# A change to a kernel

A Trainium2 kernel in Tile. Each change is traced through the code before it is run; then its result is given, and at the end why.

## The inputs

From the reference program:

~~~python
D_MODEL = 2048
BATCH = 1
SEQ = 512
DEPTH = 1
CHUNK = 64
Q_BLOCK = 128
D_SSM = D_MODEL // 2
SSD_HEADDIM = 64
SSD_HEADS = D_SSM // SSD_HEADDIM
SSD_GROUPS = 2
SSD_STATE = 128
SSD_CONV = 4
SSD_CONV_DIM = D_SSM + 2 * SSD_GROUPS * SSD_STATE
MLA_V = 128
MLA_HEADS = (D_MODEL - D_SSM) // MLA_V
MLA_NOPE = 128
MLA_ROPE = 64
MLA_Q_RANK = 512
MLA_KV_RANK = 256
ROPE_THETA = 10000.0
D_IN_PROJ = D_SSM + SSD_CONV_DIM + SSD_HEADS + MLA_Q_RANK + MLA_KV_RANK + MLA_ROPE
D_FF = 5632
FFN_CONV = 3
PLE_DIM = 256
NORM_EPS = 1e-6
kernel_name = "hybrid_ssd_mla_convffn_ple_block"
~~~

The reference program's inputs, by name, type and shape:

~~~text
x: float32 [1, 512, 2048]
p: float32 [1, 1, 512, 256]
positions: int32 [1, 512]
mix_norm_w: float32 [1, 2048]
w_in: float32 [1, 2048, 3408]
conv_w: float32 [1, 4, 1536]
conv_b: float32 [1, 1536]
dt_bias: float32 [1, 16]
a_log: float32 [1, 16]
d_skip: float32 [1, 16]
ssd_norm_w: float32 [1, 1024]
q_a_norm_w: float32 [1, 512]
w_q_b: float32 [1, 512, 1536]
kv_a_norm_w: float32 [1, 256]
w_kv_b: float32 [1, 256, 2048]
w_out: float32 [1, 2048, 2048]
ffn_norm_w: float32 [1, 2048]
w_ffn_up: float32 [1, 2048, 11264]
ffn_conv_w: float32 [1, 3, 11264]
ffn_conv_b: float32 [1, 11264]
w_ffn_down: float32 [1, 5632, 2048]
ple_norm_w: float32 [1, 2048]
w_ple_gate: float32 [1, 2048, 2048]
b_ple_gate: float32 [1, 2048]
w_ple_proj: float32 [1, 256, 2048]
ple_post_norm_w: float32 [1, 2048]
final_norm_w: float32 [2048]
~~~

## The kernel

This version passes the check below. Parts that the changes do not touch are left out, as marked.

~~~python
import math
from contextlib import ExitStack
import concourse.bass as bass
import concourse.tile as tile
from concourse import mybir
from concourse._compat import with_exitstack
F32 = mybir.dt.float32
F32R = mybir.dt.float32r
F16 = mybir.dt.float16
BF16 = mybir.dt.bfloat16
F8 = mybir.dt.float8e4
I32 = mybir.dt.int32
AF = mybir.ActivationFunctionType
ALU = mybir.AluOpType
AX = mybir.AxisListType
P = 128
S = 512
NT = S // P
DM = 2048
KT = DM // P
D_SSM = 1024
NH = 16
HD = 64
CH = 64
NST = 128
QR = 512
KVR = 256
MH = 8
NOPE = 128
ROPE = 64
VD = 128
DFF = 5632
PLE = 256
EPS = 1e-6
SCALE = 1.0 / math.sqrt(NOPE + ROPE)
BIG = 3.0e38
EXPO = 0x7F800000
XMAX = 45.26
PI = 3.1415925
RND = 12582912.0
# ... lines 41 to 46 left out
_LAYOUT = [
# ... lines 48 to 53 left out
_OFF = {}
# ... lines 55 to 58 left out
NCONST = _o
NEARLY = 128 + 16 + 4
@with_exitstack
def block_kernel(ctx, tc, ins, out, dbg=None, stop=None):
    nc = tc.nc
    PS = bass.MemoryType.PSUM
# ... lines 65 to 68 left out
    cpool = ctx.enter_context(tc.tile_pool(name="cpool", bufs=1))
    small = ctx.enter_context(tc.tile_pool(name="small", bufs=1))
    wpool = ctx.enter_context(tc.tile_pool(name="wpool", bufs=1))
    spool = ctx.enter_context(tc.tile_pool(name="spool", bufs=57))
    dpool = ctx.enter_context(tc.tile_pool(name="dpool", bufs=1, space=bass.MemoryType.DRAM))
    ph1, php = ctx.enter_context(ExitStack()), ctx.enter_context(ExitStack())
    banks = [php.enter_context(tc.tile_pool(name="psum", bufs=8, space=PS))]
    cnt = [0]
    def nm(s):
        cnt[0] += 1
        return f"{s}_{cnt[0]}"
    def slot(name, dt=F32, shape=(512,)):
        return spool.tile([P, *shape], dt, tag="s", name=nm(name))
    def bank(name):
        return banks[0].tile([P, 512], F32, tag="ps", name=nm(name))
    def tiny(name, w=4, bufs=6):
        return small.tile([P, w], F32, tag=f"t{w}_{bufs}", name=nm(name), bufs=bufs)
    def D(name, ap):
        if dbg is not None:
            dbg(nc, name, ap)
    cst = cpool.tile([P, NCONST], F32, name="cst")
    nc.scalar.dma_start(cst[:, :NEARLY], consts[:, :NEARLY])
    def C(name, a=0, b=None):
        o, w = _OFF[name]
        return cst[:, o + a:o + (w if b is None else b)]
    ident = C("ident")
    onesr = cpool.tile([P, P], F32R, name="onesr")
    nc.vector.memset(onesr.bitcast(F32), 1.0)
    ones = onesr.bitcast(F32)
    def shaped(t, shape):
        if len(shape) == 2:
            return t[:, :shape[0] * shape[1]].rearrange("p (a b) -> p a b", a=shape[0])
        return t[:, :shape[0]]
    def wload(src, shape):
        raw = wpool.tile([P, 1024], F32, tag="raw", name=nm("raw"), bufs=6)
        v = shaped(raw, shape)
        nc.sync.dma_start(v, src)
        return v
    def wparts(shape):
        hi = wpool.tile([P, 1024], F32R, tag="hi", name=nm("whi"), bufs=3)
        lo = wpool.tile([P, 1024], F32R, tag="lo", name=nm("wlo"), bufs=3)
        return shaped(hi, shape), shaped(lo, shape)
    def wsplit(src, shape):
        raw = wload(src, shape)
        hi, lo = wparts(shape)
        nc.scalar.copy(hi, raw)
        nc.vector.tensor_tensor(lo, raw, hi.bitcast(F32), ALU.subtract)
        return hi, lo
    def wunit(w, k0, nk, c0, ncol):
        return wsplit(w[k0 * P:(k0 + nk) * P, c0:c0 + ncol].rearrange("(k p) c -> p k c", p=P),
                      (nk, ncol))
    class Stream:
        def __init__(self, specs):
            self.specs, self.i = specs, 0
            self.nxt = wunit(*specs[0])
        def get(self):
            cur = self.nxt
            self.i += 1
            self.nxt = wunit(*self.specs[self.i]) if self.i < len(self.specs) else None
            return cur
    def acc3(ps, a, b, first, last):
        nc.tensor.matmul(ps, a[0], b[0], start=first, stop=False)
        nc.tensor.matmul(ps, a[0], b[1], start=False, stop=False)
        nc.tensor.matmul(ps, a[1], b[0], start=False, stop=last)
    def cols(w, k, m):
        return w[0][:, k, m * P:(m + 1) * P], w[1][:, k, m * P:(m + 1) * P]
    def split(src, name, new=None):
        hi = (new or slot)(name + "h", F32R)
        lo = (new or slot)(name + "l", F32R)
        nc.scalar.copy(hi, src)
        nc.vector.tensor_tensor(lo, src, hi.bitcast(F32), ALU.subtract)
        return hi, lo
    def split_gain(src, g, name):
        hi = slot(name + "h", F32R)
        lo = slot(name + "l", F32R)
        nc.scalar.activation(hi, src, AF.Copy, scale=g)
        nc.vector.scalar_tensor_tensor(lo, src, g, hi.bitcast(F32), ALU.mult, ALU.subtract)
        return hi, lo
    class SumSq:
        def __init__(self, name):
            self.name, self.n, self.acc, self.last = name, 0, None, None
        def add(self, src, apart=False):
            sq = slot(self.name + "sq")
            nc.scalar.activation(sq, src, AF.Square)
            if self.n == 0:
                self.acc = sq
            elif apart:
                self.last = sq
            else:
                nc.gpsimd.tensor_tensor(self.acc, self.acc, sq, ALU.add)
            self.n += 1
        def tok(self, dim):
            ps = bank(self.name + "ss")
            for t in range(NT):
                vs = [self.acc] if self.last is None else [self.acc, self.last]
                for i, v in enumerate(vs):
                    nc.tensor.matmul(ps[:, t:t + 1], v[:, t * P:(t + 1) * P], ones[:, 0:1],
                                     start=i == 0, stop=i == len(vs) - 1)
            ms = tiny("ms")
            nc.vector.tensor_scalar(ms, ps[:, :NT], 1.0 / dim, EPS, ALU.mult, ALU.add)
            self.rt = tiny("rt")
            nc.gpsimd.tensor_tensor(self.rt, ms, C("mhalf"), ALU.pow)
            return self.rt
        def diag(self):
            hi = small.tile([P, NT], F32R, tag="rth", name=nm("rth"), bufs=2)
            lo = tiny("rtl")
            nc.vector.tensor_copy(hi, self.rt)
            nc.vector.tensor_tensor(lo, self.rt, hi.bitcast(F32), ALU.subtract)
            self.dg = []
            for v in (hi.bitcast(F32), lo):
                d = slot("dg", F32R)
                nc.vector.tensor_tensor(d.rearrange("p (t q) -> p t q", t=NT),
                                        ident.unsqueeze(1).to_broadcast([P, NT, P]),
                                        v.unsqueeze(2).to_broadcast([P, NT, P]), ALU.mult)
                self.dg.append(d)
        def bcast(self):
            pb = bank(self.name + "bc")
            for i in range(2):
                nc.tensor.matmul(pb, onesr, self.dg[i], start=i == 0, stop=i == 1)
            rb = slot(self.name + "rb")
            nc.scalar.copy(rb, pb)
            return rb
    onesb = cpool.tile([P, P], BF16, name="onesb")
    nc.vector.memset(onesb, 1.0)
    junk = cpool.tile([P, 1024], F8, name="junk")
    ncol = [0]
    def scale_sum(st16, *more):
        if len(banks) == 1:
            b, o = bank("tot"), 0
        else:
            b, o = banks[1], ncol[0]
            ncol[0] += 1 + len(more)
        for i, v in enumerate((st16, *more)):
            nc.tensor.matmul(b[:, o + i:o + i + 1], onesb, v, start=True, stop=True)
        return [b[:, o + i:o + i + 1] for i in range(1 + len(more))]
    def scale_of(tot, f):
        t = small.tile([P, 1], F32, tag="sct", name=nm("sct"), bufs=4)
        p = small.tile([P, 1], F32, tag="scp", name=nm("scp"), bufs=12)
        q = small.tile([P, 1], F32, tag="scq", name=nm("scq"), bufs=8)
        nc.vector.tensor_scalar(t, tot, f, 1e-30, ALU.mult, ALU.max)
        nc.vector.tensor_scalar(p.bitcast(I32), t.bitcast(I32), EXPO, None, ALU.bitwise_and)
        nc.vector.tensor_scalar(q.bitcast(I32), t.bitcast(I32), EXPO, EXPO, ALU.bitwise_and, ALU.bitwise_xor)
        return p, q
    def stat16(st):
        s16 = small.tile([P, 1], BF16, tag="st16", name=nm("st16"), bufs=4)
        with nc.allow_low_precision("a bound, used for a power of two"):
            nc.vector.reduce_sum(s16, st, AX.X)
        return s16
    def pair16(src, q, new=None):
        w = src.shape[1]
        t = slot("h16", F16, (2, 512))
        nc.scalar.activation(t[:, 0], src, AF.Copy, scale=q)
        nc.vector.scalar_tensor_tensor(t[:, 1], src, q, t[:, 0], ALU.mult, ALU.subtract)
        return t[:, 0], t[:, 1]
    def drive(main, filler):
        debt = 0.0
        for wait in main:
            debt += wait
            while debt > 0.0 and filler is not None:
                d = next(filler, None)
                if d is None:
                    filler = None
                else:
                    debt -= d
    xd = dpool.tile([KT, P, S], F32, name="xd")
    ext = ph1.enter_context(tc.tile_pool(name="ext1", bufs=1))
    def eslot(name, dt=F32):
        return ext.tile([P, 512], dt, tag="e", name=nm(name), bufs=8)
# ... lines 237 to 247 left out
    def prep_x(kt):
        if kt == 0:
            xr[0] = shaped(wpool.tile([P, 1024], F32, tag="raw", name=nm("raw"), bufs=6), (NT, 256))
            for i in range(2):
                nc.sync.dma_start(xr[0][:, :, i * P:(i + 1) * P],
                                  x[:, i * P:(i + 1) * P].rearrange("(t p) f -> p t f", p=P))
        elif kt % 2 == 0:
            xr[0] = wload(x[:, kt * P:(kt + 2) * P].rearrange("(t p) f -> p t f", p=P), (NT, 256))
        pt = bank("xt")
# ... lines 257 to 263 left out
    def prep_w(kt):
        raw = wload(w_in[kt * P:(kt + 1) * P, 2560:3408], (848,))
        hi, lo = wparts((848,))
        for a, b, o in (((0, 256, 16), (256, 832, 16)) if kt == 0 else ((0, 832, 16),)) + ((832, 848, -832),):
            nc.scalar.copy(hi[:, a:b], raw[:, a + o:b + o])
            nc.vector.tensor_tensor(lo[:, a:b], raw[:, a + o:b + o], hi[:, a:b].bitcast(F32), ALU.subtract)
        wA.append((hi, lo))
# ... lines 271 to 331 left out
    xs = ext.tile([P, 8, S], F32, tag="big", name="xs", bufs=1)
# ... lines 333 to 399 left out
    def rotate(dst, src, rows, co, si):
        tmp = slot("rt")
        for b0 in range(0, rows, 64):
            nc.vector.tensor_tensor(tmp[b0:b0 + 32], src[b0 + 32:b0 + 64], si[b0 + 32:b0 + 64], ALU.mult)
            nc.vector.tensor_tensor(tmp[b0 + 32:b0 + 64], src[b0:b0 + 32], si[b0:b0 + 32], ALU.mult)
        nc.vector.tensor_tensor(dst[:rows], src[:rows], co[:rows], ALU.mult)
        nc.vector.tensor_tensor(dst[:rows], dst[:rows], tmp[:rows], ALU.add)
    A = {}
# ... lines 408 to 430 left out
    def mla_split():
        A["kg"] = [split_gain(kva[j], C("kvag", j, j + 1), "kg") for j in range(2)]
        yield 0.0
        A["qg"] = [split_gain(qa[j], C("qag", j, j + 1), "qg") for j in range(4)]
        yield 3.0
# ... lines 436 to 441 left out
    dtt = small.tile([P, 4, 64], F32, name="dtt")
    cda = small.tile([P, 8, 16], F32, name="cda")
    dtt = small.tile([P, NT, 64], F32, name="dtt")
    cda = small.tile([P, NT, 16], F32, name="cda")
    adh = small.tile([P, NT, 16], F32R, name="adh")
    adl = small.tile([P, NT, 16], F32, name="adl")
    strictr = cpool.tile([P, P], F32R, name="strictr")
# ... lines 449 to 462 left out
    def h3(t, h=8):
        return t.rearrange("p (h d) -> p h d", h=h)
    def ssd_group(g):
        G = {}
# ... lines 467 to 469 left out
        def seg_a(q):
# ... lines 471 to 492 left out
            bt = v["bt"] = small.tile([P, P], F32, tag="bt", name=nm("bt"), bufs=2)
            nc.scalar.copy(bt, pb[:, :P])
            cbm = v["cbm"] = small.tile([P, P], F32, tag="cbm", name=nm("cbm"), bufs=2)
# ... lines 496 to 618 left out
    def mla_pair(hp):
# ... lines 620 to 702 left out
        def transposes(i):
            for kb in range(NT):
# ... lines 705 to 713 left out
                else:
                    pf = small.tile([P, P], F32, tag="pf", name=nm("pf"), bufs=2)
                    nc.scalar.copy(pf, pt[:, cs])
                    pt_parts[i, kb] = pf
        def values(i):
# ... lines 719 to 729 left out
            if j == 0:
                ym[0] = ext.tile([P, 8, S], F32R, tag="big", name="ymh", bufs=1)
# ... lines 732 to 754 left out
                             u == 1 and k == 3)
                if u == 1:
                    for m in range(2):
                        j = cu * 2 + m
                        if xT[j] is None:
                            xT[j] = slot("xT")
                            nc.sync.dma_start(xT[j], xd[j])
                        nc.vector.tensor_tensor(xT[j], ps[m], xT[j], ALU.add)
                        done(j)
                yield 5.2
    def w_out_specs(half):
        return [(w_out, half * 8 + u * 4, 4, cu * 256, 256) for cu in range(8) for u in range(2)]
    pnd = dpool.tile([NT, 4, P, 512], F32, name="pnd")
    prs = small.tile([P, NT], F32, name="prs")
    class Proj:
        def __init__(self):
            praw = wload(p.rearrange("(t p) f -> p t f", p=P), (NT, 256))
            self.pp = []
            for k in range(2):
                pt = bank("ppt")
                for t in range(NT):
                    nc.tensor.transpose(pt[:, t * P:(t + 1) * P], praw[:, t, k * P:(k + 1) * P], ident)
                self.pp.append(split(pt, "pT"))
            self.raw, self.w = [], []
        def load(self, nb):
            self.raw.append(wload(w_proj[:, nb * 512:(nb + 1) * 512].rearrange("(k p) c -> p k c", p=P), (2, 512)))
        def split(self, nb):
            hi, lo = wparts((2, 512))
            nc.scalar.copy(hi, self.raw[nb])
            nc.vector.tensor_tensor(lo, self.raw[nb], hi.bitcast(F32), ALU.subtract)
            self.w.append((hi, lo))
        def mm(self, nb, *ts):
            w = self.w[nb]
            for t in ts:
                a = slice(t * P, (t + 1) * P)
                ps = bank("pp")
                for k in range(2):
                    acc3(ps, (self.pp[k][0][:, a], self.pp[k][1][:, a]), (w[0][:, k], w[1][:, k]),
                         k == 0, k == 1)
                pr = slot("prj")
                nc.scalar.copy(pr, ps)
                nc.gpsimd.dma_start(pnd[t, nb], pr)
    pss = small.tile([P, NT, 4], F32, name="pss")
    pload = {}
    def proj_load(t, nb, new):
        pload[t, nb] = new("prj")
        nc.sync.dma_start(pload[t, nb], pnd[t, nb])
    def proj_square(t, nb):
        nc.scalar.activation(junk[:, :512], pload[t, nb], AF.Square, accum_out=pss[:, t, nb:nb + 1], saturate=False)
    def proj_norm():
        ms = tiny("ms")
        nc.vector.reduce_sum(ms, pss, AX.X)
        nc.vector.tensor_scalar(ms, ms, 1.0 / DM, EPS, ALU.mult, ALU.add)
        nc.gpsimd.tensor_tensor(prs, ms, C("mhalf"), ALU.pow)
    def chain(*gens):
        for g in gens:
            yield from g
    def mla():
        for hp in range(4):
            yield from mla_pair(hp)
    main = mla()
    gn = gate_norm(1)
    next(gn)
    next(main)
    next(gn)
    next(main)
    next(gn)
    fill = w_out_gen(0, Stream(w_out_specs(0)), lambda j: None)
    drive(main, fill)
    for _ in fill:
        pass
    n1 = SumSq("n1")
    xg = [None] * KT
    def gain_hi(j):
        xg[j] = slot("xgh", F32R), slot("xgl", F32R)
        nc.scalar.activation(xg[j][0], xT[j], AF.Copy, scale=C("pleg", j, j + 1))
        n2.add(xT[j])
    def gain_lo(j):
        nc.vector.scalar_tensor_tensor(xg[j][1], xT[j], C("pleg", j, j + 1), xg[j][0].bitcast(F32),
                                       ALU.mult, ALU.subtract)
    NCK = DFF // 512
    class Scaled:
        def __init__(self, specs):
            self.specs, self.loaded, self.seen, self.summed, self.parted, self.done = specs, 0, 0, 0, 0, 0
            self.raw, self.sum, self.parts, self.p, self.q = {}, {}, {}, {}, {}
            self.st, self.st16, self.st16old, self.tot = {}, {}, {}, {}
            self.size = {}
            for sp in specs:
                self.size[sp[5]] = self.size.get(sp[5], 0) + 1
        def load(self, upto):
            while self.loaded < min(upto, len(self.specs)):
                i = self.loaded
                w, k0, nk, c0, ncol, g, blocks = self.specs[i]
                if i and i % 7 == 0:
                    r = ext2.tile([P, 1024], F32, tag="raw", name=nm("raw"), bufs=1)
                else:
                    r = wpool.tile([P, 1024], F32, tag="raw", name=nm("raw"), bufs=6)
                self.raw[i] = r
                nc.sync.dma_start(shaped(r, (nk, ncol)),
                                  w[k0 * P:(k0 + nk) * P, c0:c0 + ncol].rearrange("(k p) c -> p k c", p=P))
                self.loaded += 1
        def look(self, upto):
            while self.seen < min(upto, self.loaded):
                i = self.seen
                g = self.specs[i][5]
                if g not in self.st:
                    self.st[g] = [small.tile([P, 4], F32, tag="wst", name=nm("wst"), bufs=4), 0]
                st = self.st[g]
                nc.scalar.activation(junk, self.raw[i], AF.Abs, accum_out=st[0][:, st[1]:st[1] + 1],
                                     saturate=False)
                st[1] += 1
                self.seen += 1
        def stat(self):
            for g in [g for g, st in self.st.items() if st[1] == self.size[g]]:
                st, n = self.st.pop(g)
                self.st16[g] = stat16(st[:, :n])
        def early(self):
            self.st16old.update(self.st16)
            self.st16 = {}
        def total(self):
            if self.st16old:
                self.tot.update(zip(self.st16old, scale_sum(*self.st16old.values())))
                self.st16old = {}
        def scale(self):
            for g in list(self.tot):
                self.p[g], self.q[g] = scale_of(self.tot.pop(g), 2.0 ** -13)
        def sums(self, upto):
            while self.summed < min(upto, self.loaded):
                i = self.summed
                if self.specs[i][6]:
                    r = self.raw[i].rearrange("p (a b c) -> p a b c", a=2, b=4)
                    t = self.sum[i] = ext2.tile([P, 4, 2, P], F32, tag="sum", name=nm("sum"), bufs=3)
                    e = nc.gpsimd.tensor_tensor
                    e(t[:, 0], r[:, :, 0], r[:, :, 2], ALU.add)
                    e(t[:, 1], t[:, 0], r[:, :, 1], ALU.subtract)
                    e(t[:, 2], r[:, :, 1], r[:, :, 0], ALU.subtract)
                    e(t[:, 3], r[:, :, 3], t[:, 1], ALU.subtract)
                self.summed += 1
        def two(self, src, q, tag):
            n = 1
            for d in src.shape[1:]:
                n *= d
            t = wpool.tile([P, 2, n], F16, tag=tag, name=nm("w16"), bufs=3)
            v = [t[:, i] if len(src.shape) == 2 else t[:, i].rearrange("p (a b) -> p a b", a=src.shape[1])
                 for i in range(2)]
            nc.scalar.activation(v[0], src, AF.Copy, scale=q)
            nc.vector.scalar_tensor_tensor(v[1], src, q, v[0], ALU.mult, ALU.subtract)
            return t
        def split(self, upto):
            while self.parted < min(upto, len(self.specs)) and self.specs[self.parted][5] in self.q:
                i = self.parted
                r, q = self.raw.pop(i), self.q[self.specs[i][5]]
                if self.specs[i][6]:
                    a = self.two(r.rearrange("p (a b) -> p a b", a=2)[:, :, P:], q, "hi")
                    b = self.two(self.sum.pop(i).rearrange("p s a b -> p (s a b)"), q, "lo")
                    self.parts[i] = (a.rearrange("p s (a b c) -> p s a b c", a=2, b=3),
                                     b.rearrange("p s (i a c) -> p s a i c", i=4, a=2))
                else:
                    self.parts[i] = self.two(r, q, "hi")
                self.parted += 1
        def step(self):
            i = self.done
            self.early()
            self.stat()
            for f in first.pop(i, []):
                f()
            self.split(i + 3)
            self.load(i + 10)
            if i:
                self.look(i + 9)
            self.sums(i + 5)
            for f in agenda.pop(i, []):
                f()
            self.done += 1
            return self.parts.pop(i), self.specs[i][5]
        def mid(self):
            self.total()
            self.scale()
    first, agenda = {}, {}
    def plan(d, k, f):
        d.setdefault(fw.done + k - 1, []).append(f)
    PLAIN = 4
    def up_specs(c, gi):
        h, part = gi // 2, gi % 2
        return [(w_up, u * 4, 4, part * DFF + c * 512 + h * 256, 256, ("u", c, gi), c > 0 or gi >= PLAIN)
                for u in range(4)]
    def down_specs(c, cu):
        return [(w_down, c * 4, 4, cu * 256, 256, ("d", c, cu // 2), False)]
    work = []
    for c in range(NCK):
        for gi in range(4):
            work.append(("u", c, gi))
            d = (c - 2, 3) if gi == 0 else (c - 1, gi - 1)
            if d[0] >= 0:
                work.append(("d", *d))
    work += [("d", NCK - 2, 3)] + [("d", NCK - 1, i) for i in range(4)]
    fspecs = []
    for kind, c, i in work:
        if kind == "u":
            fspecs += up_specs(c, i)
        else:
            fspecs += down_specs(c, 2 * i) + down_specs(c, 2 * i + 1)
    fw = Scaled(fspecs)
    gst = tiny("gst", 1, 1)
    nc.vector.tensor_reduce(gst, C("ffng"), AX.X, ALU.max, apply_absolute_value=True)
    gp, gq = scale_of(scale_sum(stat16(gst))[0], 4 * XMAX * 2.0 ** -13)
    gs = small.tile([P, KT], F32, name="gs")
    nc.vector.tensor_scalar(gs, C("ffng"), gq, None, ALU.mult)
    cup = small.tile([P, 1], F32, name="cup")
    nc.vector.tensor_scalar(cup, gp, 0.25, None, ALU.mult)
    proj = None
    n = 0
    for _ in w_out_gen(1, Stream(w_out_specs(1)), lambda j: n1.add(xT[j], j == KT - 1)):
        n += 1
        if n == 2:
            proj = Proj()
        elif n == 6:
            fw.load(3)
        elif n in (8, 9, 10):
            fw.look(n - 7)
        elif n == 11:
            proj.load(0)
            proj.split(0)
        elif n == 13:
            fw.load(4)
            fw.look(4)
            fw.stat()
        elif n == 15:
            fw.st16old, fw.st16 = fw.st16, {}
            fw.mid()
            proj.load(1)
    D("x1", xT[5])
    xz, x0, x1, x3, x2 = {}, {}, {}, {}, {}
    lo_, hi_ = slice(0, 256), slice(256, 512)
    def two_parts(t, a, src, b):
        nc.scalar.copy(t[:, 0, a], src[:, b])
        nc.vector.tensor_tensor(t[:, 1, a], src[:, b], t[:, 0, a], ALU.subtract)
    def prep_norm(j):
        xz[j] = slot("z")
        nc.vector.scalar_tensor_tensor(xz[j], xT[j], gs[:, j:j + 1], rb1, ALU.mult, ALU.mult)
    def prep_a(j):
        if j + 2 < KT:
            prep_norm(j + 2)
        t = (x0, x1)[j % 2][j // 2] = slot("x16", F16, (2, 512))
        two_parts(t, slice(0, 512), xz[j], slice(0, 512))
    def prep_sums(kp):
        z0, z1 = xz[2 * kp], xz[2 * kp + 1]
        e = nc.gpsimd.tensor_tensor
        e(z0[:, lo_], z0[:, hi_], z0[:, lo_], ALU.subtract)
        e(z0[:, hi_], z1[:, hi_], z0[:, hi_], ALU.subtract)
        e(z1[:, hi_], z1[:, hi_], z0[:, lo_], ALU.subtract)
        e(z1[:, lo_], z1[:, hi_], z1[:, lo_], ALU.subtract)
    def prep_b(kp):
        x3[kp] = slot("x16", F16, (2, 512))
        two_parts(x3[kp], slice(0, 512), xz.pop(2 * kp), slice(0, 512))
        if kp % 2 == 0:
            x2[kp] = slot("x16", F16, (2, 512))
        two_parts(x2[kp // 2 * 2], (lo_, hi_)[kp % 2], xz[2 * kp + 1], hi_)
    def prep_c(kp):
        two_parts(x0[kp], hi_, xz.pop(2 * kp + 1), lo_)
    def blocks(kp):
        def v(t, c):
            return t[:, 0, c], t[:, 1, c]
        return (v(x0[kp], lo_), v(x1[kp], lo_), v(x1[kp], hi_), v(x3[kp], lo_),
                v(x2[kp // 2 * 2], (lo_, hi_)[kp % 2]), v(x3[kp], hi_), v(x0[kp], hi_))
    feed = ctx.enter_context(ExitStack())
    feed.enter_context(tc.manual_schedule())
    ph1.close()
    ph2 = ctx.enter_context(ExitStack())
    ext2 = ph2.enter_context(tc.tile_pool(name="ext2", bufs=1))
    proj.load(2)
    proj.mm(0, 0, 1)
    proj.split(1)
    proj.load(3)
    n1.tok(DM)
    n1.diag()
    proj.mm(0, 2, 3)
    proj.split(2)
    rb1 = n1.bcast()
    fw.load(5)
    prep_norm(0)
    prep_norm(1)
    for t in range(NT):
        prep_a(t)
        proj.mm(1, t)
    proj.split(3)
    fw.load(6)
    for t in range(NT):
        prep_a(4 + t)
        proj.mm(2, t)
    fw.split(1)
    fw.load(8)
    for t in range(NT):
        proj.mm(3, t)
    php.close()
    banks[0] = ctx.enter_context(tc.tile_pool(name="psum2", bufs=7, space=PS))
    psumt = ctx.enter_context(tc.tile_pool(name="psumt", bufs=1, space=PS))
    banks.append(psumt.tile([P, 512], F32, name="tots"))
    def fslot(name, dt=F32):
        return ext2.tile([P, 512], dt, tag="f", name=nm(name), bufs=3)
    def blocks_mm(q, parts, u):
        a, b = parts
        for p in range(2):
            b11, b21, b22, t1, t2, t3, t4 = blocks(u * 2 + p)
            a11, a22, a12 = [(a[:, 0, p, i], a[:, 1, p, i]) for i in range(3)]
            B = [(b[:, 0, p, i], b[:, 1, p, i]) for i in range(4)]
            for bank_, half, wt, xx in (
                    (0, 0, a12, b21), (0, 1, B[1], t2), (1, 0, a11, b11), (1, 1, a22, t4),
                    (2, 0, B[0], t1), (2, 1, B[3], b22), (3, 0, B[2], t3)):
                ps = q[bank_][:, half * 256:half * 256 + 256]
                st0, sp0 = u == 0 and p == 0, u == 3 and p == 1
                for i, (wi, xi) in enumerate(((0, 0), (0, 1), (1, 0))):
                    nc.tensor.matmul(ps, wt[wi], xx[xi], start=st0 and i == 0 and half == 0,
                                     stop=sp0 and i == 2, skip_group_check=True)
            if p == 0:
                fw.mid()
    def plain_mm(q, parts, u):
        w = parts.rearrange("p s (k c) -> p s k c", c=256)
        for k in range(4):
            x = (x0, x1)[k % 2][u * 2 + k // 2]
            for m in range(2):
                acc3(q[m], cols((w[:, 0], w[:, 1]), k, m), (x[:, 0], x[:, 1]), u + k == 0, u + k == 6)
            if k == 1:
                fw.mid()
    def blocks_out(q, e):
        p1, u2 = e[:, 0], e[:, 4]
        tt = nc.vector.tensor_tensor
        def halves(t):
            return t.rearrange("p (a b) -> p a b", a=2)
        tt(e[:, 2::2], halves(q[0]), p1.unsqueeze(1).to_broadcast([P, 2, 256]), ALU.add)
        tt(e[:, 3], q[2][:, :256], u2, ALU.add)
        tt(e[:, 1], q[3][:, :256], u2, ALU.add)
        tt(e[:, 0], e[:, 1], q[1][:, 256:], ALU.subtract)
        tt(e[:, 1:4:2], halves(q[2]), e[:, 1:4:2], ALU.add)
    squares = [(t, nb) for t in range(NT) for nb in range(4)]
    class Up:
        def __init__(self, c):
            self.c, self.gv, self.gate, self.parts = c, [None] * 4, [None] * 2, []
            self.st = small.tile([P, 4], F32, tag="gst", name=nm("gst"), bufs=2)
        def group(self, gi):
            h, part = gi // 2, gi % 2
            plain = self.c == 0 and gi < PLAIN
            q = [bank("pu") for _ in range(2 if plain else 4)]
            for u in range(4):
                n = gi * 4 + u
                if self.c == 0:
                    if n == 2:
                        for kp in (7, 0, 1, 2, 3, 4, 5, 6):
                            plan(agenda, 1, lambda kp=kp: prep_sums(kp))
                    if n == 0:
                        for j in range(8, 12):
                            plan(agenda, 1, lambda j=j: (prep_a(j), fw.look(j - 3)))
                    if n == 1:
                        plan(first, 1, fw.early)
                        for j in range(12, 16):
                            plan(agenda, 1, lambda j=j: prep_a(j))
                    if 8 <= n < 12:
                        plan(agenda, 1, lambda kp=n * 2 - 16: (prep_b(kp), prep_b(kp + 1)))
                if 15 <= self.c * 16 + n < 19:
                    plan(agenda, 1, lambda kp=(self.c * 16 + n - 15) * 2: (prep_c(kp), prep_c(kp + 1)))
                parts, g = fw.step()
                (plain_mm if plain else blocks_mm)(q, parts, u)
            t = part * 44 + self.c * 4 + h * 2
            taps, o = [], []
            e = None if plain else ext2.tile([P, 5, 256], F32, tag="e", name=nm("e"), bufs=2)
            us = q if plain else [e.rearrange("p a b -> p (a b)")[:, m * 512:m * 512 + 512] for m in range(2)]
            final = self.c == NCK - 1 and gi == 3
            def out():
                taps.append(small.tile([P, 6], F32, tag="taps", name=nm("taps"), bufs=3))
                nc.vector.tensor_scalar(taps[0], C("fcw", t * 3, t * 3 + 6), fw.p[g], cup, ALU.mult, ALU.mult)
                if not plain:
                    blocks_out(q, e)
            def tap(d, m):
                nc.vector.scalar_tensor_tensor(o[m][:, d:], us[m][:, :S - d], taps[0][:, m * 3 + 2 - d:m * 3 + 3 - d],
                                               o[m][:, d:], ALU.mult, ALU.add)
            def conv0():
                for m in range(2):
                    o.append((fslot if part else slot)("o"))
                    nc.scalar.activation(o[m], us[m], AF.Identity, scale=taps[0][:, m * 3 + 2:m * 3 + 3],
                                         bias=C("fcb", t + m, t + m + 1))
            def conv1():
                for m in range(2):
                    tap(1, m)
                    if plain or final:
                        tap(2, m)
            def conv2():
                for m in range(2):
                    if not plain and not final:
                        nc.scalar.activation(us[m], us[m], AF.Copy, scale=taps[0][:, m * 3:m * 3 + 1])
            def conv3():
                for m in range(2):
                    if not plain and not final:
                        nc.gpsimd.tensor_tensor(o[m][:, 2:], o[m][:, 2:], us[m][:, :S - 2], ALU.add)
                    if part:
                        (nc.vector if final else nc.gpsimd).tensor_tensor(self.gate[m], self.gate[m], o[m], ALU.mult)
            def done():
                for m in range(2):
                    if part == 0:
                        nc.scalar.activation(o[m], o[m], AF.Silu)
                    else:
                        i = h * 2 + m
                        self.gv[i] = self.gate[m]
                        nc.scalar.activation(junk[:, :512], self.gv[i], AF.Abs, accum_out=self.st[:, i:i + 1],
                                             saturate=False)
                if part == 0:
                    self.gate = o
            if not plain:
                plan(first, 1, lambda: nc.scalar.copy(e[:, 0], q[1][:, :256]))
            w = ((1, 1, 2, 2, 2, 2) if final else (1, 1, 2, 3, 3, 4) if plain else
                 (1, 2, 3, 4, 5, 6) if self.c == 0 else (1, 2, 3, 4, 5, 6))
            for k, f in zip(w, (out, conv0, conv1, conv2, conv3, done)):
                plan(first if f is out and (self.c, gi) == (1, 0) else agenda, k, f)
            if squares and self.c > 1:
                t_nb = squares.pop(0)
                plan(agenda, 2, lambda: proj_load(*t_nb, fslot))
                plan(agenda, 4, lambda: proj_square(*t_nb))
                if not squares:
                    plan(agenda, 4, proj_norm)
            if gi == 3:
                a, b, c = (3, 4, 4) if final else (7, 8, 8) if self.c == 0 else (7, 9, 10)
                plan(first, a, self.stat)
                plan(agenda, b, lambda: self.pair(0))
                plan(agenda, c, lambda: self.pair(2))
        def stat(self):
            fw.st16old[self] = stat16(self.st)
        def pair(self, a):
            self.parts += [pair16(v, fw.q[self]) for v in self.gv[a:a + 2]]
    n2 = SumSq("n2")
    def ffn_down(up, cu, inv):
        w, g = fw.step()
        w = w.rearrange("p s (k c) -> p s k c", c=256)
        if cu % 2 == 0:
            inv = small.tile([P, 1], F32, tag="inv", name=nm("inv"), bufs=3)
            nc.vector.tensor_scalar(inv, fw.p[g], fw.p[up], 0.25, ALU.mult, ALU.mult)
        pss = [bank("pn"), bank("pn")]
        for m in range(2):
            for k in range(4):
                acc3(pss[m], cols((w[:, 0], w[:, 1]), k, m), up.parts[k], k == 0, k == 3)
            if m == 0:
                fw.mid()
        for m in range(2):
            j = cu * 2 + m
            nc.vector.scalar_tensor_tensor(xT[j], pss[m], inv, xT[j], ALU.mult, ALU.add)
            if up.c == NCK - 1:
                plan(agenda, 1, lambda j=j: gain_hi(j))
                plan(agenda, 2, lambda j=j: gain_lo(j))
        return inv
    ups = {}
    for kind, c, i in work:
        if kind == "u":
            if i == 0:
                ups[c] = Up(c)
            ups[c].group(i)
        else:
            if c == NCK - 1 and i == 3:
                st = Stream([(w_gate, u * 2, 2, nb * 512, 512) for nb in range(4) for u in range(8)])
            inv = ffn_down(ups[c], 2 * i, None)
            ffn_down(ups[c], 2 * i + 1, inv)
    for k in sorted(agenda):
        for f in agenda.pop(k):
            f()
    D("x2", xT[5])
    feed.close()
    ph2.close()
    ext3 = ctx.enter_context(tc.tile_pool(name="ext3", bufs=1))
    bcs = []
    for name in ("ple_post_norm_w", "b_ple_gate", "final_norm_w"):
        b = ext3.tile([P, DM], F32, name=name)
        nc.sync.dma_start(b, ins[name][0:1, :].to_broadcast([P, DM]))
        bcs.append(b)
    pwb, bgb, fwb = bcs
    fss = small.tile([P, NT, 4], F32, name="fss")
    fms = small.tile([P, NT], F32, name="fms")
    xk, pn = {}, {}
    def x_back(nb, t):
        px = bank("pxt")
        for j in range(4):
            nc.tensor.transpose(px[:, j * P:(j + 1) * P], xT[nb * 4 + j][:, t * P:(t + 1) * P], ident)
        xk[t, nb] = slot("xk")
        nc.scalar.copy(xk[t, nb], px)
    def embed(nb, t):
        cs = slice(nb * 512, (nb + 1) * 512)
        pn[t, nb] = slot("pn")
        nc.sync.dma_start(pn[t, nb], pnd[t, nb])
        nc.vector.scalar_tensor_tensor(pn[t, nb], pn[t, nb], prs[:, t:t + 1], pwb[:, cs], ALU.mult, ALU.mult)
    rt2 = [None]
    gts = {}
    def gate_a(t, nb, ps):
        gt = gts[t, nb] = ext3.tile([P, 512], F32, tag="gt", name=nm("gt"), bufs=4)
        nc.vector.scalar_tensor_tensor(gt, ps, rt2[0][:, t:t + 1], bgb[:, nb * 512:(nb + 1) * 512],
                                       ALU.mult, ALU.add)
        nc.scalar.activation(gt, gt, AF.Sigmoid)
    def gate_b(t, nb):
        cs = slice(nb * 512, (nb + 1) * 512)
        gt, o = gts[t, nb], pn[t, nb]
        nc.vector.tensor_tensor(o, gt, o, ALU.mult)
        nc.vector.tensor_tensor(o, xk[t, nb], o, ALU.add)
        nc.scalar.activation(gt, o, AF.Square, accum_out=fss[:, t, nb:nb + 1])
        if nb < 3:
            nc.gpsimd.tensor_tensor(o, o, fwb[:, cs], ALU.mult)
        if nb == 2:
            nc.vector.reduce_sum(fms[:, t:t + 1], fss[:, t, :3], AX.X)
            nc.vector.tensor_scalar(fms[:, t:t + 1], fms[:, t:t + 1], 1.0 / DM, EPS, ALU.mult, ALU.add)
    frs = {}
    def final_a(t):
        ms = tiny("fm", 1, 4)
        nc.vector.tensor_scalar(ms, fss[:, t, 3:4], 1.0 / DM, fms[:, t:t + 1], ALU.mult, ALU.add)
        frs[t] = tiny("fr", 1, 4)
        nc.gpsimd.tensor_tensor(frs[t], ms, C("mhalf", 0, 1), ALU.pow)
    def final_b(t, nb):
        cs = slice(nb * 512, (nb + 1) * 512)
        o, fr = pn[t, nb], frs[t]
        if nb == 3:
            nc.vector.scalar_tensor_tensor(o, o, fr, fwb[:, cs], ALU.mult, ALU.mult)
        elif nb == 2 and t == NT - 1:
            nc.vector.tensor_scalar(o, o, fr, None, ALU.mult)
        else:
            nc.scalar.activation(o, o, AF.Copy, scale=fr)
        (nc.scalar if nb == 1 and t == NT - 1 else nc.sync).dma_start(out[t * P:(t + 1) * P, cs], o)
    def gate_mm(ps, t, w, kt):
        ts = slice(t * P, (t + 1) * P)
        acc3(ps, (xg[kt][0][:, ts], xg[kt][1][:, ts]), (w[0][:, kt % 2], w[1][:, kt % 2]),
             kt == 0, kt == KT - 1)
    for nb in range(4):
        ps = [bank("pg") for _ in range(NT)]
        late = 3 if nb == 3 else 0
        for u in range(8 - late):
            w = st.get()
            for k in range(2):
                for t in range(NT):
                    gate_mm(ps[t], t, w, u * 2 + k)
            if nb == 0 and u >= 1 and u <= 4:
                for t in range(NT):
                    x_back(u - 1, t)
            if nb == 0 and u == 5:
                rt2[0] = n2.tok(DM)
            if u == 4:
                for t in range(NT):
                    embed(nb, t)
        if late:
            ws = [st.get() for _ in range(late)]
            with tc.manual_schedule():
                for t in range(NT):
                    for i, w in enumerate(ws):
                        for k in range(2):
                            gate_mm(ps[t], t, w, (8 - late + i) * 2 + k)
                    gate_a(t, nb, ps[t])
                    if t > 0:
                        for i in (3, 0, 1):
                            final_b(t - 1, i)
                    gate_b(t, nb)
                    if t > 0:
                        final_b(t - 1, 2)
                    final_a(t)
                for i in (2, 0, 1, 3):
                    final_b(NT - 1, i)
        else:
            for t in range(NT):
                gate_a(t, nb, ps[t])
            for t in range(NT):
                gate_b(t, nb)
_INV_FREQ = [
    1.0, 0.7498942017555237, 0.5623413324356079, 0.4216965138912201,
    0.3162277638912201, 0.23713737726211548, 0.17782793939113617, 0.1333521455526352,
    0.10000000149011612, 0.0749894231557846, 0.05623413249850273, 0.04216964915394783,
    0.03162277489900589, 0.023713737726211548, 0.017782794311642647, 0.013335213996469975,
    0.009999999776482582, 0.007498942315578461, 0.005623413249850273, 0.0042169648222625256,
    0.003162277629598975, 0.0023713738191872835, 0.0017782794311642647, 0.0013335214462131262,
    0.0010000000474974513, 0.0007498941849917173, 0.000562341301701963, 0.0004216965171508491,
    0.0003162277571391314, 0.00023713737027719617, 0.00017782794020604342, 0.0001333521504420787,
]
_W = ["w_in", "w_q_b", "w_kv_b", "w_out", "w_ffn_up", "w_ffn_down", "w_ple_gate", "w_ple_proj"]
def _arrays(inputs):
    import numpy as np
    a = {k: np.ascontiguousarray(v) for k, v in inputs.items()}
    f = np.float32
    def cols(v):
        return v.reshape(-1, P).T
    def pad(v):
        o = np.zeros((P, v.shape[1]), f)
        o[:v.shape[0]] = v
        return o
    i, j = np.arange(P)[:, None], np.arange(P)[None, :]
    fr = np.array(_INV_FREQ, f)
    parts = {
        "ident": np.eye(P, dtype=f),
        "ones": np.ones((P, P), f),
        "mhalf": np.full((P, 4), -0.5, f),
        "strict": (i > j).astype(f),
        "tri": (i <= j).astype(f),
        "minmask": np.where((i < CH) & (j >= CH), -BIG, BIG).astype(f),
        "freq": np.tile(fr, 4)[:, None],
        "sgn": np.where((np.arange(P) % 64) < 32, 1.0, -1.0).astype(f)[:, None],
        "mixg": cols(a["mix_norm_w"]), "ffng": cols(a["ffn_norm_w"]), "pleg": cols(a["ple_norm_w"]),
        "qag": cols(a["q_a_norm_w"]), "kvag": cols(a["kv_a_norm_w"]), "ssdg": cols(a["ssd_norm_w"]),
        "convw": a["conv_w"].reshape(4, 12, P).transpose(2, 1, 0).reshape(P, 48),
        "convb": cols(a["conv_b"]),
        "dskip": np.repeat(a["d_skip"].reshape(8, 2), HD, axis=1).T,
        "dtb": pad(a["dt_bias"].reshape(16, 1)), "alog": pad(a["a_log"].reshape(16, 1)),
        "fcw": a["ffn_conv_w"].reshape(3, 88, P).transpose(2, 1, 0).reshape(P, 264),
        "fcb": cols(a["ffn_conv_b"]),
    }
    d = {"consts": np.ascontiguousarray(np.concatenate([parts[n] for n, _ in _LAYOUT], axis=1))}
    d["x"] = a["x"].reshape(S, DM)
    d["p"] = a["p"].reshape(S, PLE)
    d["positions"] = a["positions"].reshape(1, S)
    for k in _W:
        d[k] = a[k].reshape(a[k].shape[1:])
    d["b_ple_gate"] = a["b_ple_gate"].reshape(1, DM)
    d["ple_post_norm_w"] = a["ple_post_norm_w"].reshape(1, DM)
    d["final_norm_w"] = a["final_norm_w"].reshape(1, DM)
    return d
def kernel(**inputs):
    import numpy as _np
    import concourse.bacc as _bacc
    import concourse.tile as _tile
    from concourse import mybir as _mybir
    from concourse.bass_utils import run_bass_kernel_spmd as _run
    nc = _bacc.Bacc("TRN2", target_bir_lowering=False, num_devices=1)
    arrays, aps = {}, {}
    for name, a in _arrays(inputs).items():
        arrays[f"in_{name}_dram"] = a
        aps[name] = nc.dram_tensor(f"in_{name}_dram", a.shape, _mybir.dt.from_np(a.dtype),
                                   kind="ExternalInput").ap()
    out = nc.dram_tensor("out_0_dram", (S, DM), F32, kind="ExternalOutput").ap()
    with _tile.TileContext(nc) as tc:
        block_kernel(tc, aps, out)
    r = _run(nc, [arrays], core_ids=[0])
    return r.results[0]["out_0_dram"].reshape(1, S, DM)
~~~

## The check

Each version is built for the chip and then run in the instruction-level simulator with its race detector on. The run must end, and the outputs must be finite and agree with the reference within bounds. A version can fail by a data race, a semaphore race, a deadlock, NaN or inf, wrong values, a read of memory that it has not written, or a refusal by the build. The simulator fills memory that was never written with NaN and refuses most reads of bytes that still belong to an earlier tile. Tile gives a tile its slot at its first write; tiles of one tag take their slots in the order in which the code first writes them, while other ready work may be reordered; a deadlock over slots is found when the kernel is built. The race detector takes semaphore waits and drains, with what follows from them, as order. Queue order serves between TensorE's matmuls and transposes, except in the row-tile case below; on another engine it does not order a compute instruction's write after an earlier compute instruction's read, whatever the distance. It also counts as data races, when nothing orders them, two engines on one PSUM bank and 32-partition quadrant, reads included; two matmuls from different row tiles of one tiling mode into one bank and quadrant; and two Pool instructions in which different Q7 cores both read or both write the same 16 partitions, the cores being counted from each operand's start partition. A wait on an engine's compute instruction covers its earlier compute instructions. Most reads of SBUF or PSUM bytes last written under another tensor's name are refused, padding included.

## Change 1, to the kernel above

~~~diff
--- before.py
+++ after.py
@@ -952,6 +952,10 @@
     for kind, c, i in work:
         if kind == "u":
             fspecs += up_specs(c, i)
+            if (c, i) == (NCK - 1, 3):
+                fspecs += down_specs(NCK - 2, 3)
+        elif (c, i) == (NCK - 2, 1):
+            fspecs += down_specs(c, 2)
         else:
             fspecs += down_specs(c, 2 * i) + down_specs(c, 2 * i + 1)
     fw = Scaled(fspecs)
@@ -1110,8 +1114,8 @@
                             plan(agenda, 1, lambda j=j: prep_a(j))
                     if 8 <= n < 12:
                         plan(agenda, 1, lambda kp=n * 2 - 16: (prep_b(kp), prep_b(kp + 1)))
-                if 15 <= self.c * 16 + n < 19:
-                    plan(agenda, 1, lambda kp=(self.c * 16 + n - 15) * 2: (prep_c(kp), prep_c(kp + 1)))
+                if 13 <= self.c * 16 + n < 17:
+                    plan(agenda, 1, lambda kp=(self.c * 16 + n - 13) * 2: (prep_c(kp), prep_c(kp + 1)))
                 parts, g = fw.step()
                 (plain_mm if plain else blocks_mm)(q, parts, u)
             t = part * 44 + self.c * 4 + h * 2
@@ -1171,7 +1175,7 @@
                 if not squares:
                     plan(agenda, 4, proj_norm)
             if gi == 3:
-                a, b, c = (3, 4, 4) if final else (7, 8, 8) if self.c == 0 else (7, 9, 10)
+                a, b, c = (4, 5, 5) if final else (7, 8, 8) if self.c == 0 else (7, 9, 10)
                 plan(first, a, self.stat)
                 plan(agenda, b, lambda: self.pair(0))
                 plan(agenda, c, lambda: self.pair(2))
@@ -1205,6 +1209,10 @@
             if i == 0:
                 ups[c] = Up(c)
             ups[c].group(i)
+            if (c, i) == (NCK - 1, 3):
+                ffn_down(ups[NCK - 2], 3, inv1)
+        elif (c, i) == (NCK - 2, 1):
+            inv1 = ffn_down(ups[c], 2, None)
         else:
             if c == NCK - 1 and i == 3:
                 st = Stream([(w_gate, u * 2, 2, nb * 512, 512) for nb in range(4) for u in range(8)])
~~~

### Trace

1. Hunks in order.
   - Hunk 1 reorders `fspecs`: the cu=3 weights of chunk 9 (NCK = 11) move behind the four specs of up group (10, 3). Tags `raw`, `hi`, `lo`, `sum`, `wst` are involved.
   - Hunk 2 runs `prep_c` two steps earlier, at counts 13 to 16. It touches `x0` and `xz`.
   - Hunk 3 changes the final `stat`/`pair` offsets from (3, 4, 4) to (4, 5, 5).
   - Hunk 4 calls `ffn_down(ups[9], 2, None)` alone, keeps `inv1`, and calls `ffn_down(ups[9], 3, inv1)` after group (10, 3). It touches tag `inv`, `pn` banks and `xT[6]`, `xT[7]`.

2. Spec and call order. `work` near the end is u(10,2), d(9,1), u(10,3), d(9,2), d(9,3), d(10,0..3). The new `fspecs` give cu=2, four up specs, cu=3, then the pair of d(9,2). The calls take one `fw.step()` each in the same order. Before cu=2 stand 43 up groups of 4 (172 specs) and 37 down groups of 2 (74). So cu=2 is index 246, u(10,3) is 247 to 250, cu=3 is 251, and d(9,2) is 252 and 253. The total is 264. The order of consumption agrees.

3. Hunk 2: does an early `prep_c` spoil a plain matmul? `plan(agenda, 1, ...)` runs inside the same `fw.step()`, before that step's matmuls. `plain_mm` at u reads `x0[2u]` and `x0[2u+1]`. At n=13, `prep_c(0)`, `prep_c(1)` overwrite the high half of `x0[0]`, `x0[1]`, last read at n=12. At n=14 kp 2 and 3 are written, last read at n=13. At n=15 kp 4 and 5 are written while the matmuls read 6 and 7. At 16, which is c=1 n=0, kp 6 and 7 are written, and `blocks_mm` there reads 0 and 1. The sources come from `prep_sums` at n=2, and the `prep_b` reads end at n=11. No value is lost, and Tile's dependency tracking orders the rewrites after the matmul reads.

4. Hunk 3: the base of the offsets for the final group is now the cu=3 step, 251. `stat` falls at 251 + 3 = 254, and the pairs at 255. Before the change the base was 252, giving 254 and 255 as well. `done` runs at 252, the `mid` in step 254 makes `fw.q`, the pairs follow at 255, and d(10,0) starts at 256. The absolute places of `stat` and the pairs are unchanged.

5. Hunk 4: `inv1` is computed at step 246 from `fw.p[g]`. Both specs carry g = ("d", 9, 1), since 2//2 and 3//2 are both 1. The `inv` tag has three buffers and no other `inv` is made before step 251. `xT[6]` and `xT[7]` still get one addition each. This is sound in values.

6. Question: is the scale of group ("d", 9, 1) ready when spec 246 must be split? `size[g]` is 2, so `stat` waits for both 246 and 251. `look(i + 9)` covers indices up to i+8, so 251 is looked at in step 243. `stat` runs near the start of step 244 and fills `st16`. The `mid` of step 244 uses only `st16old`, which does not yet hold it. `early` in step 245 moves it, and the `mid` of step 245 sets `q`. Thus `split(249)` in step 246 can split 246 to 248, and `self.parts.pop(246)` finds its key. Python raises no KeyError.

7. For comparison, a normal up group a..a+3 is looked at complete in step a-5, gets `q` in the `mid` of a-3, and is split from step a-2. The normal split reaches index i+2. Here `self.specs[self.parted][5] in self.q` stops the loop at 246 in steps 244 and 245, so raw 246 is released two steps late.

8. Question: do the `sum` slots (three) still suffice? In step 245 `sums(250)` reaches 249, so 247, 248 and 249 are live, exactly three. Step 246 splits 247 and 248 before `sums(251)` makes 250. That count closes.

9. Question: do the raw slots suffice? There are six in `wpool` and one in `ext2` for nonzero multiples of 7. In step 243, `split(246)` has taken everything up to 245 and `load(253)` reaches 252. Live raws are 246 to 252, seven: 246 to 251 in the six `wpool` slots, and 252 = 36 * 7 in `ext2`. In step 244 the split is blocked, and then `load(254)` issues the DMA for raw 253. 253 is not a multiple of 7, so it needs a seventh `wpool` slot. The six holders all still await their split, which cannot pass 246. The first release is therefore the split of 246.

10. Does anything ahead of that split need raw 253? In step 245 `look(254)` covers 253: `nc.scalar.activation(junk, self.raw[i], AF.Abs, ...)`. In step 246 the split of 246 begins with `nc.scalar.activation(v[0], src, AF.Copy, scale=q)`, also on ScalarE and later in the code. The region is under `feed.enter_context(tc.manual_schedule())`. The Trainium skill, "PSUM — Partial Sum Buffer", says that the ScalarE queue is strict FIFO. With the code's order kept, the cycle is: DMA 253 waits for the slot of 246; that slot waits for the ScalarE and VectorE reads in the split of 246; the ScalarE read stands behind the look at 253; that look waits for DMA 253.

11. Could another release open the slot? The looks of step 244 and the `sums` only read; a raw lives until its last accessor, the split. The projection raws use the same tag, but their last readers precede these loads. The `Stream` for `w_gate` is made later still, at d(10,3). Nothing frees a `wpool` raw slot in between.

12. Could reordering save it? Only if the scheduler moved the split of 246 ahead of the look at 253 on ScalarE. The Trainium skill does not say what the manual schedule permits; its name and use point to the written order. The first write of 253 also stands before every instruction that could release its slot.

13. Unseen bodies such as `seg_a` and `scores` precede the feed and do not enter the count. Hunks 2 to 4 hold in values and order. The fault found is the eighth live raw created by stretching one scale group over six specs. The forecast is a slot deadlock around step 244, most likely found at build time.

Verdict before the run: it deadlocks (chance of passing: 7 in 100).

### Result

The version deadlocked.

~~~text
DeadlockException: Deadlock detected!
Tile raw_3123_19882 (needed by I-19883, InstDMACopy from kernel.py::853) is waiting for a slot of tag 'raw' of pool 'wpool' (bufs=6); all of that tag's slots are held by raw_3078_19490, raw_3083_19548, raw_3087_19604, raw_3096_19672, raw_3104_19723, raw_3116_19773.
Tile sum_3143_20026 (needed by I-20027, InstTensorTensor from kernel.py::888) is waiting for a slot of tag 'sum' of pool 'ext2' (bufs=3); all of that tag's slots are held by sum_3121_19831, sum_3125_19886, sum_3130_19947.
If the tiles on a line above must be live at the same time, raise bufs= for their tag or give some of them another tag.
  line 1388, in kernel: with _tile.TileContext(nc) as tc:
~~~

## Trying a fix

Steps 6, 9 and 10 found it: `raw_3123_19882` is raw 253, its six holders raws 246 to 251, and the `sum` line follows from the same blocked split. Specs 246 and 251 need separate scale groups, and 251 its own `inv`; more buffers would only enlarge the backlog.

~~~diff
--- before.py
+++ after.py
@@ -940,5 +940,5 @@
                 for u in range(4)]
     def down_specs(c, cu):
-        return [(w_down, c * 4, 4, cu * 256, 256, ("d", c, cu // 2), False)]
+        return [(w_down, c * 4, 4, cu * 256, 256, ("d", c, cu // 2, (c, cu) == (NCK - 2, 3)), False)]
     work = []
     for c in range(NCK):
@@ -1188,5 +1188,5 @@
         w, g = fw.step()
         w = w.rearrange("p s (k c) -> p s k c", c=256)
-        if cu % 2 == 0:
+        if inv is None:
             inv = small.tile([P, 1], F32, tag="inv", name=nm("inv"), bufs=3)
             nc.vector.tensor_scalar(inv, fw.p[g], fw.p[up], 0.25, ALU.mult, ALU.mult)
@@ -1211,7 +1211,7 @@
             ups[c].group(i)
             if (c, i) == (NCK - 1, 3):
-                ffn_down(ups[NCK - 2], 3, inv1)
+                ffn_down(ups[NCK - 2], 3, None)
         elif (c, i) == (NCK - 2, 1):
-            inv1 = ffn_down(ups[c], 2, None)
+            ffn_down(ups[c], 2, None)
         else:
             if c == NCK - 1 and i == 3:
~~~

Group 246 gets `q` in step 240 and is split in 244, before raw 253 loads; group 247 to 250 gets it in 244 and 251 in 245, both in time. Seven raws and two sums then stay live. The risks are one more `scp`, `scq`, `inv` and `tots` column, all well inside their limits, and a fault in the earlier `prep_c` hidden so far; its reads and writes recount cleanly. Chance of passing: 90 in 100.

The patched version passed the check.

The run confirms that separate scale groups for specs 246 and 251 end the slot deadlock; the patched version was not run on a chip. The patch cures the fault for the check and keeps the late `cu` 3 call. It gives up the scale that both halves shared, and adds a statistic, a scale and an `inv`. The cause's "more buffers would only enlarge the backlog" is too strong: by count eight `raw` slots in `wpool` would carry the loads through step 245, if the space allows, which no run tested.

## Why change 1 failed

The deciding rule is the code's slot and step arithmetic: `stat` takes up a group only after the look at its last member, its scale follows in the `mid` of the next step, and `split` stops at the first spec without one, while `load` goes on. The strict ScalarE FIFO is a skill page's. The match of slots to spec indices is inferred from name order. Before the change a group's specs were adjacent, so its scale was there by the time `split` reached its first spec.

On a chip. The build stops while the instructions are being ordered, so no program exists and nothing reaches a chip.

The trace in hindsight. Steps 6, 9 and 10 decided it, and they hold.

Step 8's count of three `sum` slots holds if the splits run. Step 12 left open what the manual schedule permits, and the result settles that no reordering rescued this build. No deciding step rested on left-out lines. Hunks 2 and 3 of change 1 stand as written in the patched version. Hunks 1 and 4 keep their reordering there, without the shared scale and `inv1`.

To carry over. When a weight stream is reordered under a shared scale, find the step in which the group's last member is looked at and its scale exists. Then count the raw slots held until that first split, and check whether a look at a later load stands ahead of the split on the same in-order engine.
